# A change to a kernel

A Trainium2 kernel in Tile. Each change is traced through the code before it is run; then its result is given, and at the end why.

## The inputs

From the reference program:

~~~python
D_MODEL = 2048
BATCH = 1
SEQ = 512
DEPTH = 1
CHUNK = 64
LEFT_CHUNKS = 8
BAND = LEFT_CHUNKS + 1
D_MIX = D_MODEL
D_ATTN = D_MIX // 2
D_CONV = D_MIX - D_ATTN
HEAD_DIM = 64
N_HEADS = D_ATTN // HEAD_DIM
REL_CLIP = 256
N_REL = 2 * REL_CLIP + 1
CONV_WIDTH = 3
D_IN_PROJ = 3 * D_ATTN + 3 * D_CONV
N_GROUPS = 4
EXPERTS_PER_GROUP = 8
N_EXPERTS = N_GROUPS * EXPERTS_PER_GROUP
TOP_K_INNER = 2
D_EXPERT = 512
MOE_BLOCK = 128
EPS = 1e-6
NEG_INF = -1e30
kernel_name = "hymba_chunk_attn_shortconv_hiermoe"
_drawn_inputs = setup_inputs
def setup_inputs(seed: int = 0) -> dict:
    key = jax.random.key(seed)
    ks = jax.random.split(key, 18)
    f32 = jnp.float32
    nrm = lambda k, shape, sc: (jax.random.normal(k, shape, f32) * sc).astype(f32)
    return {
        "x": nrm(ks[0], (BATCH, SEQ, D_MODEL), 1.0),
        "norm1": 1.0 + nrm(ks[1], (DEPTH, D_MODEL), 0.02),
        "w_in": nrm(ks[2], (DEPTH, D_MODEL, D_IN_PROJ), D_MODEL ** -0.5),
        "rel_bias": nrm(ks[3], (DEPTH, N_HEADS, N_REL), 0.1),
        "conv_w": nrm(ks[4], (DEPTH, CONV_WIDTH, D_CONV), CONV_WIDTH ** -0.5),
        "g_out_attn": 1.0 + nrm(ks[5], (DEPTH, D_ATTN), 0.02),
        "g_out_conv": 1.0 + nrm(ks[6], (DEPTH, D_CONV), 0.02),
        "w_out": nrm(ks[7], (DEPTH, D_MIX, D_MODEL), D_MIX ** -0.5),
        "norm2": 1.0 + nrm(ks[8], (DEPTH, D_MODEL), 0.02),
        "w_router_group": nrm(ks[9], (DEPTH, D_MODEL, N_GROUPS), D_MODEL ** -0.5),
        "b_router_group": nrm(ks[10], (DEPTH, N_GROUPS), 0.01),
        "w_router_expert": nrm(ks[11], (DEPTH, D_MODEL, N_EXPERTS), D_MODEL ** -0.5),
        "b_router_expert": nrm(ks[12], (DEPTH, N_EXPERTS), 0.01),
        "w_gate": nrm(ks[13], (DEPTH, N_EXPERTS, D_MODEL, D_EXPERT), D_MODEL ** -0.5),
        "w_up": nrm(ks[14], (DEPTH, N_EXPERTS, D_MODEL, D_EXPERT), D_MODEL ** -0.5),
        "w_down": nrm(ks[15], (DEPTH, N_EXPERTS, D_EXPERT, D_MODEL), D_EXPERT ** -0.5),
        "norm_final": 1.0 + nrm(ks[16], (D_MODEL,), 0.02),
    }
def setup_inputs(seed=0):
    import zlib
    import numpy as np
    out = dict(_drawn_inputs(seed))
    spreads = {}
    factors = {'g_out_attn': 2.93,
     'g_out_conv': 3.88,
     'norm2': 2.875,
     'b_router_group': 6.654,
     'b_router_expert': 7.548,
     'norm_final': 2.907}
    for name, (base, spread) in spreads.items():
        noise = np.random.default_rng([zlib.crc32(name.encode()), seed]).standard_normal(out[name].shape)
        drawn = base * np.exp(spread * noise) if base else spread * noise
        out[name] = __import__('jax').numpy.asarray(drawn.astype(out[name].dtype))
    for name, factor in factors.items():
        out[name] = (out[name] * factor).astype(out[name].dtype)
    return out
~~~

## The kernel

This version passes the check below. Parts that the changes do not touch are left out, as marked.

~~~python
from contextlib import ExitStack
import numpy as np
import concourse.bass as bass
import concourse.tile as tile
from concourse import mybir
from concourse._compat import with_exitstack
from concourse.masks import make_identity
F32 = mybir.dt.float32
F32R = mybir.dt.float32r
BF = mybir.dt.bfloat16
I32 = mybir.dt.int32
AF = mybir.ActivationFunctionType
ALU = mybir.AluOpType
AX = mybir.AxisListType
PSUM = bass.MemoryType.PSUM
P = 128
S = 512
D = 2048
KT = D // P
NT = S // P
H = 16
DH = 64
NE = 32
NG = 4
EG = 8
SLOT = 64
# ... lines 27 to 37 stand in the diff
for _k, _w in _COLS:
    _OFF[_k] = (_n, _n + _w)
# ... lines 40 to 46 stand in the diff
        kw = dict(name=name, bufs=bufs, reuse_waits="tile", side=side)
        if space is not None:
            kw["space"] = space
        return stack.enter_context(tc.tile_pool(**kw))
    cs = pool(ctx, "cs")
    sm = cs.tile([P, NSM], F32, name="sm")
    def smc(k):
        a, b = _OFF[k]
        return sm[:, a:b]
    ident = cs.tile([P, P], F32, name="ident")
# ... lines 57 to 66 left out
    def rsqrt(dst, src, scale, w):
        nc.vector.tensor_scalar(dst, src, scale, EPS, ALU.mult, ALU.add)
        nc.gpsimd.tensor_tensor(dst, dst, mhalf[:, 0:w], ALU.pow)
    p3p = pool(ctx, "p3p")
# ... lines 71 to 87 left out
    def hT(a, kt):
# ... lines 89 to 116 left out
    g1 = smc("g1")
# ... lines 118 to 143 left out
    fill = []
    def run_fill(n):
        for _ in range(min(n, len(fill))):
# ... lines 147 to 149 left out
    def proj_v(b):
        ps = [pp.tile([P, S], F32, name="pp", tag="pp") for _ in range(NT)]
        for c in range(4):
# ... lines 153 to 155 left out
            for hf in range(2):
                w = split_w(raw[:, 2 * hf:2 * hf + 2, :], [P, 2, S])
                for j in range(2):
                    kt = 4 * c + 2 * hf + j
# ... lines 160 to 167 left out
    def proj_t(hb, nfill=None):
        ps = [pp.tile([P, S], F32, name="pp", tag="pp") for _ in range(2)]
        raws = [load_w(wt[hb, c], [P, 8, 256]) for c in range(2)]
        ws = [split_w(raws[0][:, 0:4, :], [P, 4, 256])]
        for s4 in range(4):
# ... lines 173 to 176 left out
            for j in range(4):
                kt = 4 * s4 + j
# ... lines 179 to 209 left out
    def attn_tr(pt, i, par):
        n = P * (i + 1)
        tp = psT.tile([P, S], F32, name="pst", tag="pst")
# ... lines 213 to 227 left out
    def attention(g, L1, R1, R2):
        seq = []
        for c in range(2):
# ... lines 231 to 236 left out
            for i in range(NT):
                for par in range(2):
                    box = []
                    hh = 2 * c + par
# ... lines 241 to 250 left out
    for g in range(4):
        L1, R1, R2 = [], [], []
        ps = proj_t(g, FR)
# ... lines 254 to 263 left out
        ps = proj_t(4 + g, FR)
        drain_fill()
        for c in range(2):
            tmp = ap.tile([P, S], F32, name="tmp", tag="tmp", bufs=2)
            nc.vector.tensor_tensor(tmp, ps[c], rstdB, ALU.mult)
            for par in range(2):
                lo, hi = 64 * par, 64 * par + 64
                r1 = ap.tile([P, S], F32R, name="R1", tag="R1", bufs=4)
# ... lines 272 to 279 left out
    cw = smc("cw").rearrange("p (c w) -> p c w", c=8)
    for hb in range(4):
        us, ys = [], []
        ps = proj_t(8 + hb, FR)
# ... lines 284 to 287 left out
        ps = proj_t(12 + hb, FR)
# ... lines 289 to 300 left out
        ps = proj_t(16 + hb)
# ... lines 302 to 316 left out
    X = xp.tile([P, NT, D], F32, name="X")
    bt = pool(ctx, "bt")
# ... lines 319 to 322 left out
        nc.vector.tensor_tensor(wrr, wrr, smc("g2").unsqueeze(2).to_broadcast([P, KT, 64]), ALU.mult)
# ... lines 324 to 329 left out
    for pl, mm, nm in ((mcp, mC, "mC"), (map_, mA, "mA")):
        for c in (3, 2, 1, 0):
            mm[c] = (pl.tile([P, 2, S], F32R, name=f"{nm}h{c}"), pl.tile([P, 2, S], F32R, name=f"{nm}l{c}"))
    gout = smc("gout")
# ... lines 334 to 356 left out
    def out_half(db, k, m, tail=None):
        ps = [psP.tile([P, S], F32, name="po", tag="po") for _ in range(NT)]
        raws = [load_w(wo[db, 2 * k + c], [P, 4, S]) for c in range(2)]
        ws = [split_w(raws[0][:, 0:2, :], [P, 2, S])]
# ... lines 361 to 364 left out
        def add(t):
# ... lines 366 to 389 left out
    chunks = {}
# ... lines 391 to 410 left out
        chunks.setdefault(e, []).extend(load_e(s) for s in srcs[lo:hi])
    def sumsq(db, t):
        junk = bt.tile([P, S], F32, name="junk", tag="junk", bufs=1)
        nc.scalar.activation(junk, X[:, t, S * db:S * db + S], AF.Square, accum_out=ssq2[:, t, db:db + 1])
    for db in range(3):
# ... lines 416 to 419 left out
        for q in range(4):
            kt = 4 * db + q
# ... lines 422 to 424 left out
            xt = bt.tile([P, S], F32, name="x1T", tag="x1T", bufs=2)
# ... lines 426 to 432 left out
    ACC = accp.tile([P, NT, D], F32, name="ACC")
# ... lines 434 to 450 left out
        xts[t] = bt.tile([P, 4, P], F32, name="x1T", tag="x1T", bufs=2)
        nc.vector.tensor_copy(xts[t][:, 0:2, :], tr[:, 0:2, :])
        nc.scalar.copy(xts[t][:, 2:4, :], tr[:, 2:4, :])
    def first_max(m, src, n):
# ... lines 455 to 458 left out
        nc.vector.tensor_reduce(v, o, AX.X, ALU.max)
        return o, v
    def route(t):
        nc.tensor.matmul(lps[:, t, :], lgT[:, P * t:P * t + P], ident[0:64, 0:64], start=True, stop=False)
# ... lines 463 to 465 left out
        nc.vector.scalar_tensor_tensor(l, lps[:, t, 0:36], rs2[:, t:t + 1], smc("rb"), ALU.mult, ALU.add)
        o, v = first_max(mm[0][:, t:t + 1], l[:, 0:4], 4)
        nc.vector.tensor_scalar(o, o, v, OUT, ALU.is_lt, ALU.mult)
        em = rp.tile([P, 2, NE], F32, name="em", tag="em", bufs=2)
        nc.vector.tensor_tensor(em[:, 0, :].rearrange("p (g e) -> p g e", g=4),
                                l[:, 4:36].rearrange("p (g e) -> p g e", g=4),
                                o.unsqueeze(2).to_broadcast([P, 4, 8]), ALU.add)
        o1, o2 = OHk[0][:, t, :], OHk[1][:, t, :]
        o, v = first_max(mm[1][:, t:t + 1], em[:, 0, :], NE)
        nc.vector.tensor_scalar(o1, o, v, None, ALU.is_equal)
        nc.vector.scalar_tensor_tensor(em[:, 1, :], o1, OUT, em[:, 0, :], ALU.mult, ALU.add)
        o, v = first_max(mm[2][:, t:t + 1], em[:, 1, :], NE)
        nc.vector.tensor_scalar(o2, o, v, None, ALU.is_equal)
        nc.vector.tensor_tensor(OH[:, t, :], o1, o2, ALU.add)
# ... lines 480 to 488 left out
    er1 = pool(ctx, "er1", side="right")
    er2 = pool(ctx, "er2", side="right")
    prefetch(0, 10, 12)
    prefetch(1, 0, 3)
    wk = pool(ctx, "wk")
    rstack = ExitStack()
    rtp = pool(rstack, "rtp")
    psPs.close()
    psX = pool(ctx, "psX", space=PSUM)
    if "lg" in dbg:
        nc.sync.dma_start(dbg["lg"], lg)
    def rt(shape, name, dt=F32, keep=False):
# ... lines 501 to 511 stand in the diff
    RK, wtok = RW[:, :, 0, :], RW[:, :, 1, :]
    Sm = wk.tile([P, NT, 2 * SLOT], F32, name="Sm", tag="Sm", bufs=2)
    xg = wk.tile([P, KT, 2 * SLOT], F32, name="xg", tag="xg", bufs=2)
    def first_gather(pss, k0, t):
        for i, ps in enumerate(pss):
            for q in range(4):
                kt = k0 + 4 * i + q
                nc.tensor.matmul(ps[:, q, :], X[:, t, P * kt:P * kt + P], Sm[:, t, :],
                                 start=t == 0 and q == 0, stop=t == NT - 1 and q == 3)
            if t == NT - 1:
                kt = k0 + 4 * i
                nc.vector.tensor_tensor(xg[:, kt:kt + 4, :], ps,
                                        g2b[:, kt:kt + 4].unsqueeze(2).to_broadcast([P, 4, P]), ALU.mult)
    with tc.manual_schedule(engines={mybir.EngineType.PE}):
        xps = [psX.tile([P, 4, P], F32, name="xps", tag="gx", bufs=3) for _ in range(2)]
        def rank(t):
# ... lines 528 to 530 left out
            nc.vector.scalar_tensor_tensor(RK[:, t, :], rkp[:, t, :], 1.0, OH[:, t, :], ALU.add, ALU.mult)
            return nc.vector.tensor_tensor(Sm[:, t, :].rearrange("p (e s) -> p e s", e=2),
                                    iota1.unsqueeze(1).to_broadcast([P, 2, SLOT]),
                                    RK[:, t, 0:2].unsqueeze(2).to_broadcast([P, 2, SLOT]), ALU.is_equal)
# ... lines 535 to 543 left out
    def gather_units(Sm, w):
        xg = wk.tile([P, KT, w], F32, name="xg", tag="xg", bufs=2)
        box = []
        def unit(kt):
            if kt % 4 == 0:
                box.append(psX.tile([P, 4, w], F32, name="xps", tag="gx", bufs=3))
            ps = box[-1]
            for t in range(NT):
                nc.tensor.matmul(ps[:, kt % 4, :], X[:, t, P * kt:P * kt + P], Sm[:, t, :],
                                 start=t == 0, stop=t == NT - 1)
            if kt % 4 == 3:
                nc.vector.tensor_tensor(xg[:, kt - 3:kt + 1, :], ps,
                                        g2b[:, kt - 3:kt + 1].unsqueeze(2).to_broadcast([P, 4, w]), ALU.mult)
        return xg, [lambda kt=kt: unit(kt) for kt in range(KT)]
    todo = []
# ... lines 559 to 659 stand in the diff
            nc.tensor.transpose(tp[:, P * t:P * t + P], Sm[:, t, :], ident)
        ST = bt.tile([w, S], F32R, name="ST", tag="x1T", bufs=2)
        nc.vector.tensor_copy(ST, tp)
        return ST
    def comb(ST, Yh, Yl, w, t, db, base):
        sl = slice(S * db, S * db + S)
        cb = psM.tile([P, S], F32, name="cb", tag="cb", bufs=3)
        nc.tensor.matmul(cb, ST[:, P * t:P * t + P], Yh[0:w, sl], start=True, stop=False)
        nc.tensor.matmul(cb, ST[:, P * t:P * t + P], Yl[0:w, sl], start=False, stop=True)
        nc.vector.tensor_tensor(ACC[:, t, sl], base[:, t, sl], cb, ALU.add)
    def comb_units(Sm, Yh, Yl, w, base):
        box = []
        us = [lambda: box.append(slot_t(Sm, w))]
        for db in range(4):
            for t in range(NT):
                us.append(lambda t=t, db=db: comb(box[0], Yh, Yl, w, t, db, base))
        return us
    eidx, cap = smc("eidx"), smc("cap")
    NV = NE + len(HEAVY)
    MT = rt([64, 2, NE], "MT")
    nc.gpsimd.memset(MT, 0.0)
    perm = rt([P, NE], "perm", keep=True)
    npos = rt([P, NE], "npos", keep=True)
    xe = rt([P, NE], "xe", keep=True)
    xtot = rt([P, 1], "xtot", keep=True)
# ... lines 685 to 693 stand in the diff
        cntp = psL.tile([P, NE], F32, name="cntp", tag="lg")
        for t in range(NT):
            nc.tensor.matmul(cntp, onesb, OH[:, t, :], start=t == 0, stop=t == NT - 1)
        cnt, key, cmp = (rt([P, NE], n) for n in ("cnt", "key", "cmp"))
        keyc, rankc = rt([P, 1], "keyc"), rt([P, 1], "rankc")
        cntc = rt([P, 1], "cntc")
        nc.vector.tensor_copy(cnt, cntp)
        nc.vector.scalar_tensor_tensor(key, cnt, 32.0, smc("rev"), ALU.mult, ALU.add)
        nc.vector.tensor_tensor(cmp, key, esel, ALU.mult)
        nc.vector.tensor_reduce(keyc, cmp, AX.X, ALU.add)
        nc.vector.tensor_scalar(cmp, key, keyc, None, ALU.is_gt)
        nc.vector.tensor_reduce(rankc, cmp, AX.X, ALU.add)
        for k in range(2):
            q = slice(NE * k, NE * k + NE)
            nc.vector.tensor_scalar(MT[q, k, :], eidx[q], rankc[q], None, ALU.is_equal)
        nc.vector.tensor_tensor(cnt, cnt, esel, ALU.mult)
        nc.vector.tensor_reduce(cntc, cnt, AX.X, ALU.add)
        return cntc
    def by_tokens():
        tp = psR.tile([64, S], F32, name="rwt", tag="tr")
        for t in range(NT):
            nc.tensor.transpose(tp[:, P * t:P * t + P], RW[:, t, :, :].rearrange("p k e -> p (k e)"), ident)
        T = rt([64, S], "RWT")
        nc.scalar.copy(T, tp)
        return T
    def by_place(cntc, T):
        pl = psL.tile([P, NT + 1, 2, NE], F32, name="pl", tag="lg")
        for k, col in enumerate((smc("ecol"), cntc)):
            nc.tensor.matmul(pl[:, NT, k, :], col[0:NE].to_broadcast([NE, P]), MT[0:NE, 0, :], start=True, stop=True)
        for t in range(NT):
            nc.tensor.matmul(pl[:, t, :, :], T[:, P * t:P * t + P], MT, start=True, stop=True)
        nc.vector.tensor_copy(ctl[:, 0:NE], pl[0:1, NT, 0, :])
        nc.vector.tensor_copy(RWv, pl[:, 0:NT])
        nc.vector.tensor_copy(perm, pl[:, NT, 0, :])
        nc.vector.tensor_copy(npos, pl[:, NT, 1, :])
    def weights():
        gs = rt([P, NT], "gs")
        gd = rt([P, NT, 4], "gd")
        w1 = rt([P, NT], "w1")
        w2 = rt([P, NT], "w2")
        nc.vector.tensor_tensor(gd, lg[:, :, 0:4], mm[0].unsqueeze(2).to_broadcast([P, NT, 4]), ALU.subtract)
# ... lines 735 to 742 left out
        for k, wgt in enumerate((w1, w2)):
            r = rt([P, NT, 2, NE], f"rhs{k}")
            nc.vector.tensor_tensor(r[:, :, 0, :], OHk[k], wgt.unsqueeze(2).to_broadcast([P, NT, NE]), ALU.mult)
            nc.vector.tensor_tensor(r[:, :, 1, :], OHk[k], rs2.unsqueeze(2).to_broadcast([P, NT, NE]), ALU.mult)
            rhs.append(r)
        nc.vector.tensor_tensor(wtok, rhs[0][:, :, 0, :], rhs[1][:, :, 0, :], ALU.add)
        return rhs
    def slots(rhs):
        wt_ = psR.tile([64, P], F32, name="wt", tag="tr")
        for k in range(2):
            tmp = rt([P, NT, NE], f"rt{k}")
            rr = rt([P, NT], f"rr{k}")
            nc.vector.tensor_tensor(tmp, OHk[k], RK, ALU.mult)
            nc.vector.tensor_reduce(rr, tmp, AX.X, ALU.add)
            rm = rtp.tile([P, NT, 2, SLOT], F32, name="rm", tag="rm", bufs=1)
            for d in range(2):
                nc.vector.tensor_tensor(rm[:, :, d, :], iota1.unsqueeze(1).to_broadcast([P, NT, SLOT]),
                                        rr.unsqueeze(2).to_broadcast([P, NT, SLOT]), ALU.is_equal)
# ... lines 761 to 763 left out
        WT = rt([64, P], "WT")
        nc.scalar.copy(WT, wt_)
        return WT
    def slots_by_place(WT):
        wp = psR.tile([P, 2, NE], F32, name="wp", tag="tr")
        nc.tensor.matmul(wp, WT, MT, start=True, stop=True)
        nc.vector.tensor_copy(WRv[:, :, 0:NE], wp)
    box = {}
    def first(c):
        if c in (2, 4):
            ps = psX.tile([P, 4, P], F32, name="xps", tag="gx", bufs=3)
# ... lines 775 to 780 left out
            box["T"] = by_tokens()
        if c == 4:
            by_place(box["cntc"], box["T"])
        if c == 5:
            box["WT"] = slots(box["rhs"])
# ... lines 786 to 792 stand in the diff
    yp = pool(ctx, "yp")
    def sq3(ap2, a):
        return ap2.rearrange("p (a b) -> p a b", a=a)
    def pick(dst, m, row, sc, a):
        nc.vector.tensor_tensor(sc, m, row.unsqueeze(1).to_broadcast([P, a, NE]), ALU.mult)
# ... lines 798 to 807 stand in the diff
        nc.vector.tensor_tensor(npos, npos, cap, ALU.subtract)
        nc.vector.tensor_tensor(ta, npos.unsqueeze(2).to_broadcast([P, NE, 8]),
                                smc("thr").unsqueeze(1).to_broadcast([P, NE, 8]), ALU.is_gt)
# ... lines 811 to 819 stand in the diff
            nc.vector.tensor_tensor(rm[:, :, d, :], iota1.unsqueeze(1).to_broadcast([P, NT, SLOT]),
                                    rkcol.to_broadcast([P, NT, SLOT]), ALU.is_equal)
        lp = psM.tile([P, 2], F32, name="mp", tag="cb", bufs=3)
        for t in range(NT):
            nc.tensor.matmul(lp, rm[:, t, :, :], vals[:, t, :], start=t == 0, stop=t == NT - 1)
        nc.vector.tensor_copy(dst, lp)
    def ytile():
        Yh = yp.tile([P, D], F32R, name="Yh", tag="Yh", bufs=1)
        Yl = yp.tile([P, D], F32R, name="Yl", tag="Yl", bufs=1)
        return Yh, Yl
    def overflow_tables():
        nonlocal ovt
        ovt = bt.tile([P, 4, NT * NOV], F32, name="ovt", tag="ovt", bufs=1)
        RKo, Wo = (sq3(ovt[:, k, :], NT) for k in range(2))
        ta = yp.tile([P, D], F32, name="ta", tag="Yh", bufs=1)
        tb = yp.tile([P, D], F32, name="tb", tag="Yl", bufs=1)
# ... lines 836 to 839 left out
        nc.vector.tensor_tensor(cmp, eidx.unsqueeze(1).to_broadcast([P, NE, NE]),
                                eidx.unsqueeze(2).to_broadcast([P, NE, NE]), ALU.is_lt)
        pick(st, cmp, xe, cmp, NE)
        oi = eidx[:, 0:NOV].unsqueeze(2).to_broadcast([P, NOV, NE])
        nc.vector.tensor_tensor(df, oi, st.unsqueeze(1).to_broadcast([P, NOV, NE]), ALU.subtract)
        nc.vector.tensor_tensor(EO, df, xe.unsqueeze(1).to_broadcast([P, NOV, NE]), ALU.is_lt)
        nc.vector.tensor_scalar(ge, df, 0.0, None, ALU.is_ge)
        nc.vector.tensor_tensor(EO, EO, ge, ALU.mult)
        nc.vector.scalar_tensor_tensor(df, df, float(SLOT), cap.unsqueeze(1).to_broadcast([P, NOV, NE]),
                                       ALU.mult, ALU.add)
        nc.vector.tensor_tensor(df, df, EO, ALU.mult)
        nc.vector.tensor_reduce(ob, df, AX.X, ALU.add)
        pick(eo, EO, perm, df, NOV)
        nc.vector.tensor_copy(ovi, eo[0:1, :])
        for t in range(NT):
            pick(RKo[:, t, :], EO, RWv[:, t, 0, :], mo, NOV)
            nc.vector.tensor_tensor(RKo[:, t, :], RKo[:, t, :], ob, ALU.subtract)
            pick(Wo[:, t, :], EO, RWv[:, t, 1, :], mo, NOV)
    def overflow_block():
# ... lines 859 to 865 stand in the diff
        nc.vector.tensor_copy(rhs_o[:, :, 0:1], Wo[:, :, 0:1])
        nc.vector.tensor_copy(rhs_o[:, :, 1:2], rs2.unsqueeze(2))
# ... lines 868 to 878 stand in the diff
            nc.vector.tensor_copy(tmp[:, :, 0:NOV - 1], arr[:, :, 1:NOV])
            nc.vector.tensor_copy(arr[:, :, 0:NOV - 1], tmp[:, :, 0:NOV - 1])
        tmpi = wk.tile([1, NOV], I32, name="shi", tag="shi", bufs=1)
        nc.vector.tensor_copy(tmpi[:, 0:NOV - 1], ovi[:, 1:NOV])
        nc.vector.tensor_copy(ovi[:, 0:NOV - 1], tmpi[:, 0:NOV - 1])
    def overflow():
        nblk = nc.values_load(ctl[0:1, NE:NE + 1], min_val=0, max_val=NOV - 1,
                              skip_runtime_bounds_check_because="1024 picks fill at most 15 further blocks of 64")
        with tc.If(nblk > 0):
            overflow_tables()
            with tc.For_i(0, nblk):
                overflow_block()
# ... lines 891 to 902 stand in the diff
        used[0] += n
        while nload[0] < 12 * len(loads):
            m = nload[0]
            if used[0] < m + 1 - (15 if m < 24 else 14 if m < 35 else RING):
                break
            i, c = m // 12, m % 12
            pos = loads[i]
            if pos < 2:
                e = slice(pos, pos + 1)
            else:
                if i not in regs:
                    regs[i] = nc.sync.value_load(ctl[0:1, pos:pos + 1], min_val=0, max_val=NE - 1)
                e = bass.ds(regs[i], 1)
            src = wgu[e, c] if c < 8 else wd[e, c - 8]
            chunks.setdefault(pos, []).append(load_e(src.rearrange("o p f -> (o p) f")))
# ... lines 918 to 1025 stand in the diff
    x = g["x"][0]
    A = {}
    A["xr"] = x.reshape(NT, P, D).transpose(1, 0, 2)
    A["xT"] = x.T.reshape(KT, P, S).transpose(1, 0, 2)
    def col(v):
        return v.reshape(-1, P).T
    rb = np.concatenate([g["b_router_group"][0], g["b_router_expert"][0]])
    cst = {
# ... lines 1034 to 1039 stand in the diff
        "desc": np.broadcast_to(np.arange(32, 0, -1, dtype=f), (P, 32)),
# ... lines 1041 to 1054 stand in the diff
    rel = np.concatenate([g["rel_bias"][0], np.full((H, 1), NEG, f)], axis=1)
    A["b3"] = rel[:, idx].reshape(8, 2, P, S).transpose(0, 2, 1, 3)
    w = g["w_in"][0]
    A["wv"] = w[:, 2048:3072].reshape(4, 4, P, 2, S).transpose(3, 0, 2, 1, 4)
    wt = np.concatenate([w[:, 0:1024], w[:, 1024:2048], w[:, 5120:6144], w[:, 4096:5120], w[:, 3072:4096]], axis=1)
    A["wt"] = wt.reshape(2, 8, P, 20, 256).transpose(3, 0, 2, 1, 4)
    A["wo"] = g["w_out"][0].reshape(4, 4, P, 4, S).transpose(3, 0, 2, 1, 4)
    gu = np.stack([g["w_gate"][0], g["w_up"][0]], axis=2)
# ... lines 1063 to 1069 stand in the diff
    from concourse.bass_utils import run_bass_kernel_spmd as _run
    A = _layout(inputs)
    nc = _bacc.Bacc("TRN2", target_bir_lowering=False, num_devices=1)
    arrays, args = {}, []
    for name in _INS:
        a = A[name]
        arrays[f"in_{name}_dram"] = a
        args.append(nc.dram_tensor(f"in_{name}_dram", a.shape, mybir.dt.from_np(a.dtype), kind="ExternalInput").ap())
    args.append(nc.dram_tensor("out_0_dram", (P, NT, D), F32, kind="ExternalOutput").ap())
    with _tile.TileContext(nc) as tc:
        tile_hymba_moe_layer(tc, *args)
    r = _run(nc, [arrays], core_ids=[0])
    o = np.asarray(r.results[0]["out_0_dram"])
    return np.ascontiguousarray(o.transpose(1, 0, 2)).reshape(1, S, D)
~~~

## The check

Each version is built for the chip and then run in the instruction-level simulator with its race detector on. The run must end, and the outputs must be finite and agree with the reference within bounds. A version can fail by a data race, a semaphore race, a deadlock, NaN or inf, wrong values, a read of memory that it has not written, or a refusal by the build. The simulator fills memory that was never written with NaN and refuses most reads of bytes that still belong to an earlier tile. Tile gives a tile its slot at its first write; tiles of one tag take their slots in the order in which the code first writes them, while other ready work may be reordered; a deadlock over slots is found when the kernel is built.

## Change 1, to the kernel above

~~~diff
--- before.py
+++ after.py
@@ -27,11 +27,11 @@
 NOV = 16
 RING = 11
 HEAVY = (2, 3)
-LIGHT = 20
+LIGHT = 22
 EPS = 1e-6
 NEG = -1e30
 OUT = -1e30
-_COLS = [("g1", 16), ("gout", 16), ("g2", 16), ("cw", 24), ("rb", 36),
+_COLS = [("g1", 16), ("gout", 16), ("g2", 16), ("nf", 16), ("cw", 24), ("rb", 36),
          ("iota1", 64), ("desc", 32), ("ecol", 1), ("eidx", 32), ("thr", 8), ("rev", 32), ("cap", 32)]
 _OFF = {}
 _n = 0
@@ -40,7 +40,7 @@
     _n += _w
 NSM = _n
 @with_exitstack
-def tile_hymba_moe_layer(ctx, tc, xr, xT, smalls, wr, nf, b3, wv, wt, wo, wgu, wd, out, dbg=None):
+def tile_hymba_moe_layer(ctx, tc, xr, xT, smalls, wr, b3, wv, wt, wo, wgu, wd, out, dbg=None):
     nc = tc.nc
     dbg = dbg or {}
     def pool(stack, name, bufs=1, space=None, side="left"):
@@ -501,11 +501,12 @@
         return (wk if keep else rtp).tile(shape, dt, name=name)
     iota1 = smc("iota1")
     g2b = smc("g2")
-    def select(rkcols, n, w=SLOT):
-        Sm = wk.tile([P, NT, n * w], F32, name="Sm", tag="Sm", bufs=2)
-        nc.vector.tensor_tensor(Sm.rearrange("p t (e s) -> p t e s", e=n),
-                                iota1[:, 0:w].unsqueeze(1).unsqueeze(1).to_broadcast([P, NT, n, w]),
-                                rkcols.unsqueeze(3).to_broadcast([P, NT, n, w]), ALU.is_equal)
+    def select(blocks, col):
+        n = sum(w for w, _, _ in blocks)
+        Sm = wk.tile([P, NT, n], F32, name="Sm", tag="Sm", bufs=2)
+        for w, o, c in blocks:
+            nc.vector.tensor_tensor(Sm[:, :, o:o + w], iota1[:, 0:w].unsqueeze(1).to_broadcast([P, NT, w]),
+                                    col(c).to_broadcast([P, NT, w]), ALU.is_equal)
         return Sm
     rkp = psL.tile([P, NT, NE], F32, name="rkp", tag="lg")
     RW = rt([P, NT, 2, NE], "RW", keep=True)
@@ -559,101 +560,65 @@
     def run(n):
         for _ in range(min(n, len(todo))):
             todo.pop(0)()
-    def gate_up(xg, offs, ch, nf_, pre=None):
-        pss = [psX.tile([P, S], F32, name="gu", tag="gx", bufs=3) for _ in offs]
+    def gate_up(xg, blocks, ch, fill, pre=None):
+        pss = [psX.tile([P, S], F32, name="gu", tag="gx", bufs=3) for _ in blocks]
         for c in range(8):
             w = ch[c].rearrange("p (j g f) -> p j g f", j=2, g=2)
             if pre is not None:
                 pre(c)
-            for j in range(2):
-                kt = 2 * c + j
-                for o, ps in zip(offs, pss):
+            for (n, o, _), ps in zip(blocks, pss):
+                for j in range(2):
                     for g in range(2):
-                        nc.tensor.matmul(ps[64 * g:64 * g + 64, :], xg[:, kt, o:o + SLOT], w[:, j, g, :],
-                                         start=kt == 0, stop=kt == KT - 1)
-            run(nf_ if isinstance(nf_, int) else nf_[c])
+                        r = 64 * g if n == SLOT else 64 * j + 32 * g
+                        q = 2 * c + j if n == SLOT else c
+                        nc.tensor.matmul(ps[r:r + n, :], xg[:, 2 * c + j, o:o + n], w[:, j, g, :],
+                                         start=q == 0, stop=q == (KT - 1 if n == SLOT else 7))
+            run(fill if isinstance(fill, int) else fill[c])
         return pss
-    def act1(ps, rcol):
-        sg = bt.tile([SLOT, S], F32, name="sg", tag="junk", bufs=1)
-        a = bt.tile([SLOT, S], F32, name="a", tag="r1", bufs=1)
-        nc.scalar.activation(sg, ps[0:64, :], AF.Silu, scale=rcol[0:64])
-        nc.vector.scalar_tensor_tensor(a, ps[64:128, :], rcol[64:128], sg, ALU.mult, ALU.mult)
+    def act1(n, ps, rcol):
+        sg = bt.tile([n, S], F32, name="sg", tag="junk", bufs=1)
+        if n == SLOT:
+            a = bt.tile([SLOT, S], F32, name="a", tag="r1", bufs=1)
+            nc.scalar.activation(sg, ps[0:64, :], AF.Silu, scale=rcol[0:64])
+            nc.vector.scalar_tensor_tensor(a, ps[64:128, :], rcol[64:128], sg, ALU.mult, ALU.mult)
+            return a
+        g2 = bt.tile([SLOT, S], F32, name="g2t", tag="x1T", bufs=2)
+        a = g2[0:32, :]
+        nc.scalar.copy(g2, ps[64:128, :])
+        nc.vector.tensor_tensor(sg, ps[0:32, :], g2[0:32, :], ALU.add)
+        nc.scalar.activation(sg, sg, AF.Silu, scale=rcol[0:32])
+        nc.vector.tensor_tensor(a, ps[32:64, :], g2[32:64, :], ALU.add)
+        nc.vector.scalar_tensor_tensor(a, a, rcol[0:32], sg, ALU.mult, ALU.mult)
         return a
-    def act2(a):
-        tp = psM.tile([P, 4, SLOT], F32, name="mp", tag="cb", bufs=3)
+    def act2(n, a):
+        tp = psM.tile([P, 4, n], F32, name="mp", tag="cb", bufs=3)
         for f in range(4):
-            nc.tensor.transpose(tp[:, f, :], a[:, P * f:P * f + P], ident[0:64, 0:64])
-        aT = wk.tile([P, 4, SLOT], F32, name="aT", tag="aT", bufs=2)
+            nc.tensor.transpose(tp[:, f, :], a[:, P * f:P * f + P], ident[0:n, 0:n])
+        aT = wk.tile([P, 4, n], F32, name="aT", tag="aT", bufs=2)
         nc.scalar.copy(aT, tp)
         return aT
-    def down(halves, ch, Yh, Yl, nf_, post=None):
+    def down(parts, ch, Yh, Yl, mid):
+        ws = [ch[8 + db].rearrange("p (f c) -> p f c", f=4) for db in range(4)]
+        def block(n, r0, aT, wc, db):
+            k = P // n
+            ps = psX.tile([P, 256], F32, name="dn", tag="dn", bufs=2)
+            for f in range(4):
+                for q in range(k):
+                    nc.tensor.matmul(ps[n * q:n * q + n, :], aT[:, f, :],
+                                     ws[db + q // 2][:, f, 256 * (q % 2):256 * (q % 2) + 256],
+                                     start=f == 0, stop=f == 3)
+            for q in range(k):
+                c0 = 512 * db + 256 * q
+                src, wq = ps[n * q:n * q + n, :], wc[n * q:n * q + n]
+                nc.scalar.activation(Yh[r0:r0 + n, c0:c0 + 256], src, AF.Copy, scale=wq)
+                nc.vector.scalar_tensor_tensor(Yl[r0:r0 + n, c0:c0 + 256], src, wq,
+                                               Yh[r0:r0 + n, c0:c0 + 256].bitcast(F32), ALU.mult, ALU.subtract)
         for db in range(4):
-            w = ch[8 + db].rearrange("p (f c) -> p f c", f=4)
-            for aT, wcol, r0 in halves:
-                ps = psX.tile([P, 256], F32, name="dn", tag="dn", bufs=2)
-                for f in range(4):
-                    for hh in range(2):
-                        nc.tensor.matmul(ps[64 * hh:64 * hh + 64, :], aT[:, f, :], w[:, f, 256 * hh:256 * hh + 256],
-                                         start=f == 0, stop=f == 3)
-                for hh in range(2):
-                    c0 = 512 * db + 256 * hh
-                    src = ps[64 * hh:64 * hh + 64, :]
-                    wc = wcol[64 * hh:64 * hh + 64]
-                    nc.scalar.activation(Yh[r0:r0 + 64, c0:c0 + 256], src, AF.Copy, scale=wc)
-                    nc.vector.scalar_tensor_tensor(Yl[r0:r0 + 64, c0:c0 + 256], src, wc,
-                                                   Yh[r0:r0 + 64, c0:c0 + 256].bitcast(F32), ALU.mult, ALU.subtract)
-            if post is not None:
-                post(db)
-            run(nf_)
-    def gate_up_light(xg, o, ch, nf_, pre=None):
-        ps = psX.tile([P, S], F32, name="gu", tag="gx", bufs=3)
-        for c in range(8):
-            w = ch[c].rearrange("p (j g f) -> p j g f", j=2, g=2)
-            if pre is not None:
-                pre(c)
-            for j in range(2):
-                for g in range(2):
-                    r = 64 * j + 32 * g
-                    nc.tensor.matmul(ps[r:r + 32, :], xg[:, 2 * c + j, o:o + 32], w[:, j, g, :],
-                                     start=c == 0, stop=c == 7)
-            run(nf_)
-        return ps
-    def act_light(ps, rcol):
-        g2 = bt.tile([SLOT, S], F32, name="g2t", tag="x1T", bufs=2)
-        sg = bt.tile([32, S], F32, name="sg", tag="junk", bufs=1)
-        a = bt.tile([32, S], F32, name="a", tag="r1", bufs=1)
-        nc.scalar.copy(g2, ps[64:128, :])
-        nc.vector.tensor_tensor(sg, ps[0:32, :], g2[0:32, :], ALU.add)
-        nc.vector.tensor_tensor(a, ps[32:64, :], g2[32:64, :], ALU.add)
-        nc.scalar.activation(sg, sg, AF.Silu, scale=rcol[0:32])
-        nc.vector.scalar_tensor_tensor(a, a, rcol[0:32], sg, ALU.mult, ALU.mult)
-        tp = psM.tile([P, 4, 32], F32, name="mp", tag="cb", bufs=3)
-        run(2)
-        for f in range(4):
-            nc.tensor.transpose(tp[:, f, :], a[:, P * f:P * f + P], ident[0:32, 0:32])
-        aT = wk.tile([P, 4, 32], F32, name="aTl", tag="aT", bufs=2)
-        nc.scalar.copy(aT, tp)
-        run(1)
-        return aT
-    def down_light(aT, ch, w32, Yh, Yl, r0, nf_, post=None):
-        for dp in range(2):
-            ps = psX.tile([P, 256], F32, name="dn", tag="dn", bufs=2)
-            ws = [ch[8 + 2 * dp + b].rearrange("p (f c) -> p f c", f=4) for b in range(2)]
-            for f in range(4):
-                for k in range(4):
-                    nc.tensor.matmul(ps[32 * k:32 * k + 32, :], aT[:, f, :],
-                                     ws[k // 2][:, f, 256 * (k % 2):256 * (k % 2) + 256],
-                                     start=f == 0, stop=f == 3)
-            for k in range(4):
-                c0 = 1024 * dp + 256 * k
-                src, wc = ps[32 * k:32 * k + 32, :], w32[32 * k:32 * k + 32]
-                nc.scalar.activation(Yh[r0:r0 + 32, c0:c0 + 256], src, AF.Copy, scale=wc)
-                nc.vector.scalar_tensor_tensor(Yl[r0:r0 + 32, c0:c0 + 256], src, wc,
-                                               Yh[r0:r0 + 32, c0:c0 + 256].bitcast(F32), ALU.mult, ALU.subtract)
-            if post is not None:
-                post(2 * dp)
-                post(2 * dp + 1)
-            run(nf_)
+            if db == 2:
+                run(mid)
+            for p in parts:
+                if p[0] == SLOT or db % 2:
+                    block(*p, db if p[0] == SLOT else db - 1)
     def slot_t(Sm, w):
         tp = psM.tile([w, S], F32, name="mp", tag="cb", bufs=3)
         for t in range(NT):
@@ -685,9 +650,9 @@
     ctl = rt([1, NE + 1], "ctl", I32, keep=True)
     ovi = rt([1, NOV], "ovi", I32, keep=True)
     RWv = rt([P, NT, 2, NE], "RWv", keep=True)
-    RKh = rt([P, NT, len(HEAVY), 2], "RKh", keep=True)
+    RKh = rt([P, NT, len(HEAVY)], "RKh", keep=True)
     WRv = rt([P, 2, NV], "WRv", keep=True)
-    W32 = rt([P, NE - LIGHT], "W32", keep=True)
+    W32 = rt([P, NV - LIGHT], "W32", keep=True)
     Wh = rt([P, NT, len(HEAVY), 2], "Wh", keep=True)
     ovt = None
     def counts():
@@ -786,7 +751,7 @@
         if c == 7:
             slots_by_place(box["WT"])
     with tc.manual_schedule(engines={mybir.EngineType.PE}), tc.issue_after(sel_end.ins):
-        ps_first, = gate_up(xg, (0,), chunks[0], 0, first)
+        ps_first, = gate_up(xg, [(SLOT, 0, 0)], chunks[0], 0, first)
     rstack.close()
     psB.close()
     psM = pool(ctx, "psM", space=PSUM, side="right")
@@ -798,10 +763,9 @@
         nc.vector.tensor_reduce(dst, sc, AX.X, ALU.add)
     def order():
         for k in range(4):
-            nc.vector.tensor_copy(W32[32 * k:32 * k + 32, :], WRv[0:32, 0, LIGHT:NE])
+            nc.vector.tensor_copy(W32[32 * k:32 * k + 32, 0:NE - LIGHT], WRv[0:32, 0, LIGHT:NE])
         for j, h in enumerate(HEAVY):
-            nc.vector.tensor_copy(RKh[:, :, j, 0:1], RWv[:, :, 0, h:h + 1])
-            nc.vector.tensor_scalar(RKh[:, :, j, 1:2], RWv[:, :, 0, h:h + 1], -float(SLOT), None, ALU.add)
+            nc.vector.tensor_scalar(RKh[:, :, j:j + 1], RWv[:, :, 0, h:h + 1], -float(SLOT), None, ALU.add)
             nc.vector.tensor_copy(Wh[:, :, j, 0:1], RWv[:, :, 1, h:h + 1])
             nc.vector.tensor_copy(Wh[:, :, j, 1:2], rs2.unsqueeze(2))
         ta = yp.tile([P, NE, 8], F32, name="ta", tag="Yl", bufs=1)
@@ -811,9 +775,10 @@
         nc.vector.tensor_reduce(xe, ta, AX.X, ALU.add)
         nc.vector.tensor_reduce(xtot, xe, AX.X, ALU.add)
         nc.vector.tensor_copy(ctl[:, NE:NE + 1], xtot[0:1, :])
-    def order_heavy():
-        for j, h in enumerate(HEAVY):
-            slot_values(WRv[:, :, NE + j], RKh[:, :, j, 1:2], Wh[:, :, j, :])
+    def order_heavy(j):
+        slot_values(WRv[:, :, NE + j], RKh[:, :, j:j + 1], Wh[:, :, j, :])
+        for k in range(4):
+            nc.vector.tensor_copy(W32[32 * k:32 * k + 32, NE - LIGHT + j:NE - LIGHT + j + 1], WRv[0:32, 0, NE + j:NE + j + 1])
     def slot_values(dst, rkcol, vals):
         rm = bt.tile([P, NT, 2, SLOT], F32, name="rm", tag="r1", bufs=1)
         for d in range(2):
@@ -859,7 +824,7 @@
         e = nc.sync.value_load(ovi[0:1, 0:1], min_val=0, max_val=NE - 1)
         RKo, Wo, tmp = (sq3(ovt[:, k, :], NT) for k in range(3))
         rhs_o = sq3(ovt[:, 3, 0:2 * NT], NT)
-        So = select(RKo[:, :, 0:1], 1)
+        So = select([(SLOT, 0, 0)], lambda c: RKo[:, :, 0:1])
         xo, us = gather_units(So, SLOT)
         for u in us:
             u()
@@ -868,11 +833,11 @@
         wro = wk.tile([P, 2], F32, name="wro", tag="wro", bufs=1)
         slot_values(wro, RKo[:, :, 0:1], rhs_o)
         ch = [load_e(wgu[bass.ds(e, 1), c].rearrange("o p f -> (o p) f")) for c in range(8)]
-        ps, = gate_up(xo, (0,), ch, 0)
+        ps, = gate_up(xo, [(SLOT, 0, 0)], ch, 0)
         ch += [load_e(wd[bass.ds(e, 1), c].rearrange("o p f -> (o p) f")) for c in range(4)]
-        aT = act2(act1(ps, wro[:, 1:2]))
+        aT = act2(SLOT, act1(SLOT, ps, wro[:, 1:2]))
         Yh, Yl = ytile()
-        down([(aT, wro[:, 0:1], 0)], ch, Yh, Yl, 0)
+        down([(SLOT, 0, aT, wro[:, 0:1])], ch, Yh, Yl, 0)
         for u in comb_units(So, Yh, Yl, SLOT, ACC):
             u()
         for arr in (RKo, Wo):
@@ -891,12 +856,16 @@
             for t in range(NT):
                 for db in range(4):
                     sumsq_f(t, db)
+    def full(c, o):
+        return c, [(SLOT, o, c)]
+    def half(c, o):
+        return c, [(32, o, c)]
     mids = [i for i in range(2, LIGHT) if i not in HEAVY]
-    N = [tuple(mids[i:i + 2]) for i in range(0, len(mids), 2)]
-    Hv = [(h, NE + j) for j, h in enumerate(HEAVY)]
-    Q = [tuple(range(i, i + 4)) for i in range(LIGHT, NE, 4)]
-    units = [(0, 1), Q[0], Hv[0], Q[1], Hv[1], Q[2]] + N
-    loads = [c for u in units for c in u if c < NE]
+    N = [[full(mids[i], 0), full(mids[i + 1], SLOT)] for i in range(0, len(mids), 2)]
+    Hv = [[(h, [(SLOT, 0, h), (32, SLOT, NE + j)]), half(LIGHT + j, 96)] for j, h in enumerate(HEAVY)]
+    Q = [[half(c + k, 32 * k) for k in range(4)] for c in range(LIGHT + len(HEAVY), NE, 4)]
+    units = [[full(0, 0), full(1, SLOT)], Q[0], Hv[0], Hv[1]] + N[:-2] + [Q[1]] + N[-2:]
+    loads = [e for u in units for e, _ in u]
     regs = {}
     used = [0]
     def pump(n):
@@ -918,108 +887,156 @@
     nfb = None
     ssf = rt([P, NT, 4], "ssf", keep=True)
     rsf = rt([P, NT], "rsf", keep=True)
-    prev = None
-    def sumsq_f(t, db):
+    prev = []
+    def sumsq_f(t, db, src=None):
         jnk = bt.tile([P, S], F32, name="jnk", tag="junk", bufs=1)
-        nc.scalar.activation(jnk, ACC[:, t, S * db:S * db + S], AF.Square, accum_out=ssf[:, t, db:db + 1])
-    def wcol(c):
-        return WRv[:, 0, c:c + 1]
+        nc.scalar.activation(jnk, ACC[:, t, S * db:S * db + S] if src is None else src, AF.Square, accum_out=ssf[:, t, db:db + 1])
     def rcol(c):
         return WRv[:, 1, c:c + 1]
-    def vcols(u):
-        if u[1] >= NE:
-            return RKh[:, :, u[1] - NE, :]
-        return RWv[:, :, 0, u[0]:u[-1] + 1:u[1] - u[0]]
+    def wcol(n, c):
+        return WRv[:, 0, c:c + 1] if n == SLOT else W32[:, c - LIGHT:c - LIGHT + 1]
+    def rkcol(c):
+        return RWv[:, :, 0, c:c + 1] if c < NE else RKh[:, :, c - NE:c - NE + 1]
     def rows(p):
-        n = len(units[p])
-        Sm = select(vcols(units[p]), n, P // n)
+        Sm = select([b for _, bl in units[p] for b in bl], rkcol)
         return (Sm,) + gather_units(Sm, P)
-    def late(p):
-        return p == 1 or units[p - 1][1] >= NE
     def gather_to(g, n):
         while len(g) > KT - n:
             g.pop(0)()
     def step(p):
-        nonlocal cur, prev, nfb
-        c0, c1 = units[p][:2]
+        nonlocal cur, prev
         Sm, xg, gu_ = cur
         cur = None
-        last, heavy = p == len(units) - 1, c1 >= NE
-        if prev is not None:
-            todo.extend(comb_units(*prev, 2 * SLOT, X if p == 1 else ACC))
-            prev = None
-        if p and not last and not late(p + 1):
+        todo.extend(prev)
+        if p == 1:
+            todo.extend([lambda j=j: order_heavy(j) for j in range(len(HEAVY))])
+        if p:
             cur = rows(p + 1)
             todo.extend([lambda g=cur[2], n=n: gather_to(g, n + 1) for n in range(KT)])
         Yh, Yl = ytile()
-        if p == 1:
-            order_heavy()
         def pre(c):
-            gather_to(gu_, min(KT, 2 * (c + c % 2) + 4) if late(p) else KT)
-        if len(units[p]) == 4:
-            for i, c in enumerate(units[p]):
-                ps = gate_up_light(xg, 32 * i, chunks[c], 1, pre)
-                pump(8)
-                aT = act_light(ps, rcol(c))
-                down_light(aT, chunks[c], W32[:, c - LIGHT:c - LIGHT + 1], Yh, Yl, 32 * i, 1)
-                pump(4)
-        elif heavy:
-            ps0, ps1 = gate_up(xg, (0, SLOT), chunks[c0], 2, pre)
-            pump(8)
-            run(1)
-            aTs = [act2(act1(ps, rcol(c))) for ps, c in ((ps0, c0), (ps1, c1))]
-            down([(aTs[0], wcol(c0), 0), (aTs[1], wcol(c1), SLOT)], chunks[c0], Yh, Yl, 0)
-            pump(4)
-        else:
+            gather_to(gu_, min(KT, 2 * (c + c % 2) + 4))
+        quad = len(units[p]) == 4
+        for i, (e, blocks) in enumerate(units[p]):
             if p == 0:
-                ps = ps_first
+                fill, gap, aft, mid = 0, 0, 0, 0
+            elif quad:
+                fill, gap, aft, mid = 1, 2 if i else 6, 1 if i else 2, 0
             else:
-                ps, = gate_up(xg, (0,), chunks[c0], (2, 2, 2, 2, 2, 2, 1, 1), pre)
-            pump(8)
-            if p:
-                run(5)
-                aT = act2(act1(ps, rcol(c0)))
-            else:
+                fill, gap, aft, mid = 1 if i else (2, 2, 2, 2, 2, 2, 1, 1), 2 if i else 4, 1, 1
+            if p == 0 and i == 0:
+                pss = [ps_first]
                 order()
                 cur = rows(1)
-                a = act1(ps, rcol(0))
-                gather_to(cur[2], 5)
-                aT = act2(a)
-            down([(aT, wcol(c0), 0)], chunks[c0], Yh, Yl, 1 if p else 0)
-            pump(4)
-            if last:
-                run(len(todo))
-                nfb = wk.tile([P, D], F32, name="nfb", tag="xg", bufs=2)
-                nc.scalar.dma_start(nfb, nf.to_broadcast([P, D]))
-                ST = slot_t(Sm, 2 * SLOT)
-            ps, = gate_up(xg, (SLOT,), chunks[c1], (1, 1, 1, 1, 1, 1, 1, 0) if p else 2)
+            else:
+                pss = gate_up(xg, blocks, chunks[e], fill, pre)
             pump(8)
-            run(len(todo))
-            a = act1(ps, rcol(c1))
+            acts = [act1(n, ps, rcol(c)) for (n, _, c), ps in zip(blocks, pss)]
             if p == 0:
-                gather_to(cur[2], 10)
-            aT = act2(a)
-            def finish(db):
-                for t in range(NT):
-                    comb(ST, Yh, Yl, 2 * SLOT, t, db, ACC)
-                    sumsq_f(t, db)
-            down([(aT, wcol(c1), SLOT)], chunks[c1], Yh, Yl, 0, finish if last else None)
+                gather_to(cur[2], 5 * i + 5)
+            if i == len(units[p]) - 1:
+                gap = max(gap, len(todo) - aft - mid)
+            run(gap)
+            aTs = [act2(n, a) for (n, _, _), a in zip(blocks, acts)]
+            run(aft)
+            down([(n, o, aT, wcol(n, c)) for (n, o, c), aT in zip(blocks, aTs)], chunks[e], Yh, Yl, mid)
             pump(4)
         run(len(todo))
-        if not last:
-            prev = (Sm, Yh, Yl)
+        prev = comb_units(Sm, Yh, Yl, 2 * SLOT, ACC if p else X)
+        prev.pop(0)()
+    def last_step(p):
+        Sm, xg, gu_ = cur
+        todo.extend(prev)
+        gather_to(gu_, KT)
+        def slot_t2(i):
+            tp = psM.tile([P, S], F32, name="mp", tag="cb", bufs=3)
+            for t in range(NT):
+                for r in (0, SLOT):
+                    nc.tensor.matmul(tp[r:r + SLOT, P * t:P * t + P], Sm[:, t, SLOT * i:SLOT * i + SLOT], ident,
+                                     start=True, stop=True)
+            ST = bt.tile([P, S], F32R, name="ST", tag="x1T", bufs=2)
+            nc.vector.tensor_copy(ST, tp)
+            return ST
+        def down1(db, aT, wc, ch, Y):
+            w = ch[8 + db].rearrange("p (f c) -> p f c", f=4)
+            ps = psX.tile([P, 256], F32, name="dn", tag="dn", bufs=2)
+            for f in range(4):
+                for hh in range(2):
+                    nc.tensor.matmul(ps[64 * hh:64 * hh + 64, :], aT[:, f, :], w[:, f, 256 * hh:256 * hh + 256],
+                                     start=f == 0, stop=f == 3)
+            for hh in range(2):
+                sl = slice(512 * db + 256 * hh, 512 * db + 256 * hh + 256)
+                src, wh = ps[64 * hh:64 * hh + 64, :], wc[64 * hh:64 * hh + 64]
+                nc.scalar.activation(Y[0:64, sl], src, AF.Copy, scale=wh)
+                nc.vector.scalar_tensor_tensor(Y[64:128, sl], src, wh, Y[0:64, sl].bitcast(F32),
+                                               ALU.mult, ALU.subtract)
+        def comb1(ST, Y, t, db):
+            sl = slice(S * db, S * db + S)
+            cb = psM.tile([P, S], F32, name="cb", tag="cb", bufs=3)
+            nc.tensor.matmul(cb, ST[:, P * t:P * t + P], Y[:, sl], start=True, stop=True)
+            nc.vector.tensor_tensor(ACC[:, t, sl], ACC[:, t, sl], cb, ALU.add)
+        def gain(q):
+            tp = psM.tile([P, S], F32, name="mp", tag="cb", bufs=3)
+            for k in range(4):
+                nc.tensor.transpose(tp[:, P * k:P * k + P], smc("nf")[:, 4 * q + k:4 * q + k + 1].to_broadcast([P, P]),
+                                    ident)
+            nc.scalar.copy(nfb[:, S * q:S * q + S], tp)
+        def begin(t):
+            ps = psX.tile([P, S], F32, name="end", tag="gx", bufs=3)
+            nc.tensor.matmul(ps, ident, ACC[:, t, 3 * S:D], start=True, stop=False)
+            ends.append(ps)
+        ends = []
+        for i, (c, blocks) in enumerate(units[p]):
+            Y = yp.tile([P, D], F32R, name="Y", tag="YhYl"[2 * i:2 * i + 2], bufs=1)
+            if i:
+                STs = []
+                todo.insert(0, lambda: STs.append(slot_t2(1)))
+            ps, = gate_up(xg, blocks, chunks[c], (5, 3, 3, 3, 3, 3, 2, 1) if i else 2)
+            pump(8)
+            a = act1(SLOT, ps, rcol(c))
+            if i == 0:
+                ST = slot_t2(i)
+            run(len(todo) if i else 4)
+            aT = act2(SLOT, a)
+            if i == 0:
+                for db in range(4):
+                    run(1)
+                    down1(db, aT, wcol(SLOT, c), chunks[c], Y)
+                pump(4)
+                todo.extend([lambda q=q: gain(q) for q in range(4)])
+                todo.extend([lambda t=t, db=db, ST=ST, Y=Y: comb1(ST, Y, t, db) for db in (3, 0, 1, 2) for t in range(NT)])
+                todo.extend([lambda t=t: begin(t) for t in range(2)])
+        ST = STs[0]
+        for db in range(4):
+            down1(db, aT, wcol(SLOT, c), chunks[c], Y)
+            if db:
+                for t in range(NT):
+                    comb1(ST, Y, t, db - 1)
+                    sumsq_f(t, db - 1)
+        for t, ps in enumerate(ends):
+            nc.tensor.matmul(ps, ST[:, P * t:P * t + P], Y[:, 3 * S:D], start=False, stop=True)
+            sumsq_f(t, 3, ps)
+            nc.vector.tensor_copy(ACC[:, t, 3 * S:D], ps)
+        for t in range(len(ends), NT):
+            comb1(ST, Y, t, 3)
+            sumsq_f(t, 3)
     cur = (Sm, xg, [])
     for p in range(len(units)):
         if cur is None:
             cur = rows(p)
+        if p == len(units) - 1:
+            nfb = wk.tile([P, D], F32, name="nfb", tag="xg", bufs=2)
         with tc.manual_schedule(engines={mybir.EngineType.PE}):
-            step(p)
+            step(p) if p < len(units) - 1 else last_step(p)
     overflow()
-    nc.vector.tensor_reduce(rsf, ssf, AX.X, ALU.add)
-    rsqrt(rsf, rsf, 1.0 / D, NT)
     for t in range(NT):
-        nc.vector.scalar_tensor_tensor(ACC[:, t, :], ACC[:, t, :], rsf[:, t:t + 1], nfb, ALU.mult, ALU.mult)
-        nc.sync.dma_start(out[:, t, :], ACC[:, t, :])
+        nc.vector.tensor_reduce(rsf[:, t:t + 1], ssf[:, t, :], AX.X, ALU.add)
+        rsqrt(rsf[:, t:t + 1], rsf[:, t:t + 1], 1.0 / D, 1)
+        for db in range(4):
+            sl = slice(S * db, S * db + S)
+            nc.vector.scalar_tensor_tensor(ACC[:, t, sl], ACC[:, t, sl], rsf[:, t:t + 1],
+                                           nfb[:, sl], ALU.mult, ALU.mult)
+            nc.sync.dma_start(out[:, t, sl], ACC[:, t, sl])
 def _layout(inputs):
     f = np.float32
     g = {k: np.asarray(v) for k, v in inputs.items()}
@@ -1034,6 +1051,7 @@
         "g1": col(g["norm1"][0]),
         "gout": np.concatenate([col(g["g_out_attn"][0]), col(g["g_out_conv"][0])], axis=1),
         "g2": col(g["norm2"][0]),
+        "nf": col(g["norm_final"]),
         "cw": g["conv_w"][0].reshape(3, 8, P).transpose(2, 1, 0).reshape(P, 24),
         "rb": np.broadcast_to(rb, (P, 36)),
         "iota1": np.broadcast_to(np.arange(1, 65, dtype=f), (P, 64)),
@@ -1041,14 +1059,13 @@
         "ecol": np.arange(P, dtype=f).reshape(P, 1) % 32,
         "eidx": np.broadcast_to(np.arange(32, dtype=f), (P, 32)),
         "rev": np.broadcast_to(np.concatenate([[4e5, 2e5], np.arange(29, -1, -1)]).astype(f), (P, 32)),
-        "cap": np.broadcast_to(np.where(np.isin(np.arange(32), HEAVY), 128,
+        "cap": np.broadcast_to(np.where(np.isin(np.arange(32), HEAVY), 96,
                                         np.where(np.arange(32) >= LIGHT, 32, 64)).astype(f), (P, 32)),
         "thr": np.broadcast_to(np.arange(0, 512, 64, dtype=f), (P, 8)),
     }
     A["smalls"] = np.concatenate([cst[k] for k, _ in _COLS], axis=1)
     wr = np.concatenate([g["w_router_group"][0], g["w_router_expert"][0], np.zeros((D, 28), f)], axis=1)
     A["wr"] = wr.reshape(KT, P, 64).transpose(1, 0, 2)
-    A["nf"] = g["norm_final"].reshape(1, D)
     dist = 384 + np.arange(P)[:, None] - np.arange(S)[None, :]
     idx = np.clip(dist, -256, 256) + 256
     idx = np.where((np.arange(P)[:, None] < 64) & (np.arange(S)[None, :] >= 448), 513, idx)
@@ -1063,7 +1080,7 @@
     A["wgu"] = gu.reshape(NE, 8, 2, P, 2, 512).transpose(0, 1, 3, 2, 4, 5).reshape(NE, 8, P, 2048)
     A["wd"] = g["w_down"][0].reshape(NE, 4, P, 4, S).transpose(0, 3, 2, 1, 4).reshape(NE, 4, P, D)
     return {k: np.ascontiguousarray(v, dtype=v.dtype) for k, v in A.items()}
-_INS = ["xr", "xT", "smalls", "wr", "nf", "b3", "wv", "wt", "wo", "wgu", "wd"]
+_INS = ["xr", "xT", "smalls", "wr", "b3", "wv", "wt", "wo", "wgu", "wd"]
 def kernel(**inputs):
     import concourse.bacc as _bacc
     import concourse.tile as _tile
~~~

### Trace

1. Inventory, in diff order.
- `LIGHT` 20 to 22; column "nf" enters `sm`; `nf` leaves the signature, `_INS` and `_layout`.
- `select` takes (width, offset, place) blocks and writes `Sm` [P, 4, n].
- `gate_up` covers widths 64 and 32 (psX tag gx, 3 slots). `act1`/`act2` take n; the light `a` lives inside `g2t` (tag x1T). `down` mixes widths (tag dn, 2 slots).
- `RKh` becomes [P,4,2], `W32` [P,12]; `order_heavy(j)` fills the extra `W32` columns; cap of HEAVY 128 to 96.
- New unit table; `step` rewritten; new `last_step` with `slot_t2`, `down1`, `comb1`, `gain`, `begin`; per-tile output tail.

2. Inputs. Signature order xr, xT, smalls, wr, b3, wv, wt, wo, wgu, wd equals `_INS`. `_COLS` and `cst` both hold "nf" with 16 columns, and `smalls` is concatenated from `_COLS`. The load of `sm` is in left-out lines; nothing printed shows a fixed column number. Growth is 64 bytes in `sm`, less 32 in `RKh`; `W32` was 12 wide and is 34 - 22 = 12.

3. Units. `mids` is 4..21, 18 places, so nine N. Q is 24..27 and 28..31; Hv uses 2, 3, 22, 23. With 0, 1 that is 2 + 8 + 4 + 18 = 32 loads. Heavy columns: 0:64 for h, 64:96 for NE+j, 96:128 for place 22+j. Everything is covered with no overlap.

4. Heavy overflow half. `RKh` is rank - 64, so ranks 65..96 match `iota1[:, 0:32]`; unpicked tokens give -64 and match none. Cap 96 makes further blocks start at rank 97 through `cap` in `df`. Width 32 and the cap agree. The 15-block bound holds: a further block at places with cap 64 costs at least about 65 picks, and light overflow needs places 2..21 filled with 33 or more each.

5. Are `WRv[:, :, NE+j]` and its `W32` columns written before use? `order_heavy` enters `todo` at p == 1, and `run(len(todo))` closes step 1. First readers outside `order_heavy` are `rcol(NE+j)` and `wcol(32, NE+j)`, in step 2 for j = 0 and in step 3 for j = 1. Index c - LIGHT = 10 + j, the same as NE - LIGHT + j. Its `rm` has tag r1; step 1 is a quad whose `a` sits in x1T. `RKh` itself is written in `order()`, before `rows(2)`.

6. PSUM groups in `gate_up`. Width 32: r = 64j + 32g, four separate quadrants, each starting at c = 0 and stopping at c = 7. Width 64: q = 2c + j, start only at 0, stop at 15. The Trainium skill (PSUM page) makes the zero region bank by written quadrants, so no start clears another group. Sums of j=0 and j=1 are joined in `act1`: `g2[0:32]` is j1 gate, `g2[32:64]` is j1 up. `sg` reads `g2[0:32]` before `a` overwrites it, both on VectorE through tracked tiles. Each add has one PSUM input only.

7. `down`. Width 64, q = 0,1: `ws[db]`, c0 = 512db + 256q. Width 32 runs at db = 1, 3 with base 0, 2: `ws[base + q // 2]`, c0 up to 1024 + 1024 - 256 = 1792. All 2048 columns are written. Destination rows r0 = o agree with the `Sm` columns. The scale column is repeated for each partition group: `slots` and `slot_values` duplicate both halves and `W32` has four copies.

8. Chunks. After 12k uses the ring term allows m up to 12k + 10, so eight gate chunks exist, and `pump(8)` precedes `down`, where `ws` takes ch[11]. `last_step` also pumps 8 before `down1`.

9. Can Yh/Yl (bufs=1) deadlock? The old pair is released only after 16 combs (`prev.pop(0)()` already ran `slot_t`). PE order is manual, so it is enough that all 16 precede the first `down` of the next step. Quad i=0: 8 fill + gap 6 + aft 2 = 16, exactly. Full or heavy i=0: 14 + 4 = 18. Last step i=0: fill 2 x 8 = 16. All suffice; in step 1 the combs head the list, before `order_heavy`.

10. x1T, two slots. One holds the previous ST through its combs, the other turns over among `g2t`, each released by its transposes. ST at step end takes a slot free after `run(len(todo))`. In a heavy unit `a` of width 64 is in r1 and the light one in x1T, so both may live before `act2`; aT has 2 slots for the two results.

11. gx, three slots. A heavy unit holds two `gu` plus one open gather tile. p=0 gathers to 5 then 10, leaving one open group. In step 1, `pre` gives 4, 8, 8, 12, 12, 16 for c = 0..5 while c reads kt 2c and 2c+1, so c=2 needs 8 (have 8), c=4 needs 12 (have 12), c=6 needs 16 (have 16). Each gather group is drained before its reader.

12. Last step, second expert. `todo` holds slot_t2(1), 4 gains, 16 comb1, 2 begins = 23; fills are 5+3+3+3+3+3+2+1 = 23. gx then holds the gate tile and two `end` tiles: exactly three, with no later gather. Does `begin` read ACC before the first expert's db=3 combine? Those combs precede it in `todo` and write `ACC[:, t, 3S:D]`; the read is a tracked RAW. The `end` tile has its own bank, so other starts do not clear its open group; the closing matmul has start=False. The seed comes through PE by an identity matmul, as the PSUM page of the Trainium skill asks.

13. `slot_t2`: lhsT [128,64], ident [128,128], out 64 rows at r = 0 and 64, so ST stacks the same transpose twice. `Y` has high parts in rows 0:64 and residuals in 64:128; K=128 adds them. Columns 0:512 of ST are all written. Y tags are "Yh" and "Yl"; both are full size. ST for i=0 takes the second x1T slot, and STs[0] takes the one freed by the finished previous combs.

14. `gain`: transposing column 4q+k broadcast gives out[p, n] = nf[n], i.e. norm_final[128(4q+k)+n]. `nfb` takes an xg slot (8 KiB, the same size) after the second-last unit's gate_up. Four gains fill all 2048 columns before the tail.

15. Sums of squares: db 0..2 for every t in the loop, db 3 from `ps` for t = 0,1 and after comb1 for t = 2,3. ssf is complete. ScalarE and VectorE both read `ps`; Tile orders same-bank accesses. Overflow, if taken, recomputes ssf. The per-column `rsqrt` uses `mhalf[:, 0:1]`.

16. No fault is found. The riskiest accesses are the single-buffered Yh/Yl, closed by the count 8 + 6 + 2 = 16, and the `end` tiles, closed by three gx slots with no gather left. Residual risk lies in left-out lines (the load of `sm`) and in whether the build takes a zero-step operand in `transpose`, on which the Trainium skill does not say anything. The forecast is a pass.

Verdict before the run: it passes the check (chance of passing: 83 in 100).

### Result

The version passed the check.

## Why change 1 passed

A near version deadlocked:

~~~text
DeadlockException: Deadlock detected!
Tile xps_12389 (needed by I-12328, BassTileConditionalBlock from kernel.py::852) is waiting for a slot of tag 'gx' of pool 'psX' (bufs=3); all of that tag's slots are held by last_12247, last_12249, last_12251.
If the tiles on a line above must be live at the same time, raise bufs= for their tag or give some of them another tag.
  line 1093, in kernel: with _tile.TileContext(nc) as tc:
~~~

From that version to this one (the hunks that bear on the fault; 2 others are left out):

~~~diff
--- before.py
+++ after.py
@@ -889,5 +889,4 @@
     rsf = rt([P, NT], "rsf", keep=True)
     prev = []
-    tails = []
     def sumsq_f(t, db, src=None):
         jnk = bt.tile([P, S], F32, name="jnk", tag="junk", bufs=1)
@@ -982,4 +982,9 @@
                                     ident)
             nc.scalar.copy(nfb[:, S * q:S * q + S], tp)
+        def begin(t):
+            ps = psX.tile([P, S], F32, name="end", tag="gx", bufs=3)
+            nc.tensor.matmul(ps, ident, ACC[:, t, 3 * S:D], start=True, stop=False)
+            ends.append(ps)
+        ends = []
         for i, (c, blocks) in enumerate(units[p]):
             Y = yp.tile([P, D], F32R, name="Y", tag="YhYl"[2 * i:2 * i + 2], bufs=1)
@@ -1000,22 +1005,20 @@
                 pump(4)
                 todo.extend([lambda q=q: gain(q) for q in range(4)])
-                todo.extend([lambda t=t, db=db, ST=ST, Y=Y: comb1(ST, Y, t, db) for db in range(4) for t in range(NT)])
+                todo.extend([lambda t=t, db=db, ST=ST, Y=Y: comb1(ST, Y, t, db) for db in (3, 0, 1, 2) for t in range(NT)])
+                todo.extend([lambda t=t: begin(t) for t in range(2)])
         ST = STs[0]
-        sl = slice(3 * S, D)
         for db in range(4):
             down1(db, aT, wcol(SLOT, c), chunks[c], Y)
-            if db == 2:
-                for t in range(NT):
-                    pl = psX if t < 3 else psM
-                    ps = pl.tile([P, S], F32, name="last", tag="gx" if t < 3 else "cb", bufs=3)
-                    nc.tensor.matmul(ps, ident, ACC[:, t, sl], start=True, stop=False)
-                    tails.append(ps)
             if db:
                 for t in range(NT):
                     comb1(ST, Y, t, db - 1)
                     sumsq_f(t, db - 1)
-        for t in range(NT):
-            nc.tensor.matmul(tails[t], ST[:, P * t:P * t + P], Y[:, sl], start=False, stop=True)
-            sumsq_f(t, 3, tails[t])
+        for t, ps in enumerate(ends):
+            nc.tensor.matmul(ps, ST[:, P * t:P * t + P], Y[:, 3 * S:D], start=False, stop=True)
+            sumsq_f(t, 3, ps)
+            nc.vector.tensor_copy(ACC[:, t, 3 * S:D], ps)
+        for t in range(len(ends), NT):
+            comb1(ST, Y, t, 3)
+            sumsq_f(t, 3)
     cur = (Sm, xg, [])
     for p in range(len(units)):
@@ -1032,5 +1035,5 @@
         for db in range(4):
             sl = slice(S * db, S * db + S)
-            nc.vector.scalar_tensor_tensor(ACC[:, t, sl], tails[t] if db == 3 else ACC[:, t, sl], rsf[:, t:t + 1],
+            nc.vector.scalar_tensor_tensor(ACC[:, t, sl], ACC[:, t, sl], rsf[:, t:t + 1],
                                            nfb[:, sl], ALU.mult, ALU.mult)
             nc.sync.dma_start(out[:, t, sl], ACC[:, t, sl])
~~~

The place that could break is the 3-slot tag `gx` in `psX`. The near version opened tiles `last` for t = 0, 1, 2 there, and its output loop read `tails[t] if db == 3` after `overflow()`. The conditional block in `overflow()` needs `gx` too: `gather_units` opens `xps`, and `gate_up` opens `gu`. The message says this: `xps_12389`, needed by a `BassTileConditionalBlock`, waits while `last_12247`, `last_12249` and `last_12251` hold all three slots. Their last reads come after the block, so no slot can be freed. Whether the block would be taken at run time does not matter to slot allocation at build time.

The passing version opens only two such tiles, in `begin`. After the closing matmul and `sumsq_f(t, 3, ps)` it runs `nc.vector.tensor_copy(ACC[:, t, 3 * S:D], ps)`, all before `overflow()`. The output loop reads `ACC`, `rsf`, `nfb` and `ssf` but no `end` tile, so both `end` tiles are released first. Two tiles also leave one slot for the last gate tile: 1 + 2 = 3.

The deciding rule, that a tile keeps its slot until its last reader, comes from the message and the code. Two tiles read after the block would leave only one slot for it; whether that builds was not run.

On a chip. No chip run of this version is shown, and a pass in the simulator leaves that open.

The trace in hindsight. The forecast was right, but the decisive risk was not closed. Step 12 is false in "exactly three, with no later gather", and step 16 repeats it as "with no gather left": `overflow()` comes later, and `overflow_block` gathers 16 units through four `xps` tiles in `gx`. What protects them is the copy to `ACC`, which step 15 passed by. The recounts hold: fills 5+3+3+3+3+3+2+1 = 23 against 1+4+16+2 = 23, and 8+6+2 = 16 combs before the first quad `down`. Step 2 rested on the left-out load of `sm`. The pass settles for the build and simulator the doubts about that load and about the broadcast operand of `transpose`.

To carry over. When a change keeps PSUM tiles open to the end of a kernel, find each tile's last reader and count the slots of its tag that any later code, including a conditional overflow block, still needs.
